# A change to a kernel

A Trainium2 kernel in Tile for eight cores. Each change is traced through the code before it is run; then its result is given, and at the end why.

## The inputs

From the reference program:

~~~python
D_MODEL = 2048
BATCH = 1
SEQ = 512
DEPTH = 1
MIX_WIDTH = D_MODEL
GLA_HEADS = 4
GLA_DV = MIX_WIDTH // 2 // GLA_HEADS
GLA_DK = GLA_DV // 2
GLA_RANK = 16
GLA_TAU = 16.0
GLA_CHUNK = 64
ATT_HEADS = 16
ATT_HD = (MIX_WIDTH - GLA_HEADS * GLA_DV) // ATT_HEADS
DILATED_PATTERNS = ((128, 1), (512, 4), (2048, 16))
PEER_NKEYS = 128
PEER_EXPERTS = PEER_NKEYS * PEER_NKEYS
PEER_HEADS = 8
PEER_TOPK = 16
PEER_DQ = 256
PEER_TOKEN_BLOCK = 64
EPS = 1e-6
NEG = -1e30
GLA_QK = GLA_HEADS * GLA_DK
GLA_V = GLA_HEADS * GLA_DV
ATT_W = ATT_HEADS * ATT_HD
IN_SPLITS = (GLA_QK, GLA_QK, GLA_V, GLA_V, GLA_RANK, GLA_RANK, ATT_W, ATT_W, ATT_W)
IN_WIDTH = sum(IN_SPLITS)
kernel_name = "hymba_gla_dilated_peer_encoder"
_drawn_inputs = setup_float32
def setup_float32(seed: int = 0) -> dict:
    key = jax.random.key(0)
    ks = jax.random.split(key, 20)
    nrm = lambda k, shape, scale: jax.random.normal(k, shape, jnp.float32) * scale
    L = DEPTH
    return {
        "x": nrm(ks[0], (BATCH, SEQ, D_MODEL), 1.0),
        "norm1_g": 1.0 + nrm(ks[1], (L, D_MODEL), 0.02),
        "w_in": nrm(ks[2], (L, D_MODEL, IN_WIDTH), D_MODEL ** -0.5),
        "gla_gate_up_f": nrm(ks[3], (L, GLA_RANK, GLA_QK), GLA_RANK ** -0.5),
        "gla_gate_bias_f": nrm(ks[4], (L, GLA_QK), 0.1),
        "gla_gate_up_b": nrm(ks[5], (L, GLA_RANK, GLA_QK), GLA_RANK ** -0.5),
        "gla_gate_bias_b": nrm(ks[6], (L, GLA_QK), 0.1),
        "gla_norm_g": 1.0 + nrm(ks[7], (L, GLA_DV), 0.02),
        "att_norm_g": 1.0 + nrm(ks[8], (L, ATT_W), 0.02),
        "w_out": nrm(ks[9], (L, MIX_WIDTH, D_MODEL), MIX_WIDTH ** -0.5),
        "norm2_g": 1.0 + nrm(ks[10], (L, D_MODEL), 0.02),
        "peer_w_q": nrm(ks[11], (L, D_MODEL, PEER_HEADS * PEER_DQ), D_MODEL ** -0.5),
        "peer_sub_keys": nrm(ks[12], (L, PEER_HEADS, 2, PEER_NKEYS, PEER_DQ // 2), (PEER_DQ // 2) ** -0.5),
        "peer_u": nrm(ks[13], (L, PEER_EXPERTS, D_MODEL), D_MODEL ** -0.5),
        "peer_v": nrm(ks[14], (L, PEER_EXPERTS, D_MODEL), 0.5),
        "final_norm_g": 1.0 + nrm(ks[15], (D_MODEL,), 0.02),
    }
def setup_float32(seed=0):
    import zlib
    import numpy as np
    out = dict(_drawn_inputs(seed))
    spreads = {}
    factors = {}
    for name, (base, spread) in spreads.items():
        noise = np.random.default_rng([zlib.crc32(name.encode()), seed]).standard_normal(out[name].shape)
        drawn = base * np.exp(spread * noise) if base else spread * noise
        out[name] = __import__('jax').numpy.asarray(drawn.astype(out[name].dtype))
    for name, factor in factors.items():
        out[name] = (out[name] * factor).astype(out[name].dtype)
    return out
def setup_inputs():
    return {k: jnp.asarray(v).astype(jnp.bfloat16) for k, v in setup_float32(0).items()}
~~~

## The kernel

This version passes the check below. Parts that the changes do not touch are left out, as marked.

~~~python
import contextlib
import numpy as np
import ml_dtypes
import concourse.bass as bass
from concourse import mybir
bf = mybir.dt.bfloat16
f32 = mybir.dt.float32
u32 = mybir.dt.uint32
i32 = mybir.dt.int32
ALU = mybir.AluOpType
ACT = mybir.ActivationFunctionType
AX = mybir.AxisListType
ALL8 = ("core_a", "core_b", "hbm")
GRP = [list(range(8))]
EPS = 1e-6
D, S, P = 2048, 512, 128
NG = 4
NJ = 16
ET = mybir.EngineType
SP, PE, ACTE, DVE, POOL = ET.SP, ET.PE, ET.Activation, ET.DVE, ET.Pool
def input_shard_spec():
    return {
# ... lines 23 to 33 left out
def _logc_rows():
    d = np.abs(np.arange(-511, 512))
    cnt = (d <= 64).astype(int) + ((d % 4 == 0) & (d <= 256)) + (d % 16 == 0)
    logc = np.where(cnt > 0, np.log(np.maximum(cnt, 1)), -1e30)
    idx = np.arange(896)[None, :] + 127 - np.arange(128)[:, None]
    return logc[idx].astype(np.float32)
def _slope_rows():
    slopes = (2.0 ** (-8.0 * np.arange(1, 17) / 16)).astype(np.float32)
    return np.repeat(-slopes.reshape(8, 1, 2), 128, axis=1).reshape(1024, 2).copy()
def _consts():
    p = np.arange(128)
    same = (p[:, None] // 64) == (p[None, :] // 64)
    mf = (same & (p[:, None] <= p[None, :])).astype(np.float32)
    mb = (same & (p[:, None] >= p[None, :])).astype(np.float32)
    ident = np.eye(128, dtype=np.float32)
    iota = np.tile(p[None, :].astype(np.float32), (128, 1))
    blk = ((p[:, None] % 16) == (p[None, :] % 16)).astype(np.float32)
    return np.concatenate([mf, mb, ident, iota, blk], axis=1)
def kernel(tc, ins, outs):
    nc = tc.nc
    out = outs[0]
    V, A, G, T = nc.vector, nc.scalar, nc.gpsimd, nc.tensor
# ... lines 56 to 59 left out
    hscr = nc.dram_tensor("hscr", [64, D], f32)
    ld = nc.sync.dma_start
# ... lines 62 to 68 left out
    KB = 1024
# ... lines 70 to 75 left out
    ):
        def at_(shape, dt, name, off):
            return ar.tile(shape, dt, name=name, offset=int(off * KB))
        UT, ut_pool = [], []
        def ut_load(rng):
            for i in rng:
                t = at_([P, 16, 128], bf, f"ut{i}", 16 + 4 * i) if i < 12 else ut_pool[0].tile([P, 16, 128], bf, name=f"ut{i}")
                nc.sync.dma_start_transpose(out=t[:], in_=ins["peer_u"][0, i * 128:(i + 1) * 128, :])
                UT.append(t)
        cst = cp.tile([P, 640], bf, name="cst")
        mf, mb, ident, iota = (cst[:, 128 * i:128 * (i + 1)] for i in range(4))
        ones = cp.tile([P, P], bf, name="ones")
        V.memset(ones[:], 1.0)
        epst = cp.tile([P, 1], f32, name="epst")
        V.memset(epst[:], EPS)
        onef = cp.tile([P, 1], f32, name="onef")
        V.memset(onef[:], 1.0)
        qsc = cp.tile([P, 1], f32, name="qsc")
        V.memset(qsc[:], float(np.log(128.0 ** -0.5)))
        mhalf = cp.tile([P, 1], f32, name="mhalf")
        V.memset(mhalf[:], -0.5)
        ebase = cp.tile([P, 1], f32, name="ebase")
        V.memset(ebase[:], float(np.e))
        idf = cp.tile([P, P], f32, name="idf")
        g1 = cp.tile([P, 16], bf, name="g1")
        g2 = cp.tile([P, 16], bf, name="g2")
        gng = cp.tile([P, 1], bf, name="gng")
        ang = cp.tile([P, 1], bf, name="ang")
        gup = cp.tile([P, 2, P], bf, name="gup")
        V.memset(gup[:], 0.0)
        gfin = cp.tile([P, 256], bf, name="gfin")
        skT = cp.tile([P, 1, 256], bf, name="skT")
        wq = ar2.tile([P, 16, 256], bf, name="wq", offset=0)
        xown = cp.tile([P, 16, 64], bf, name="xown")
        h = cp.tile([P, 16, 64], f32, name="h")
        warm = cp.tile([P, 512], bf, name="warm")
        R2 = cp.tile([P, 8, 64], f32, name="R2")
        R2f = R2[:].rearrange("p r t -> p (r t)")
        qT = cp.tile([P, 2, 2, S], bf, name="qT")
# ... lines 115 to 119 left out
        ):
# ... lines 121 to 133 left out
            def rows(a, b):
                return w_in[128 * a:128 * b].rearrange("(k p) n -> p k n", p=P)
            def load_qk(eng, a, b, off):
                for k in range(a, b):
                    eng.dma_start(out=w[:, k, 0:256].rearrange("p (t n) -> p t n", t=2),
                                  in_=w_in[128 * k:128 * (k + 1), 0:1024].rearrange("p (t n) -> p t n", t=2)[:, :, bass.ds(off, 128)])
            def load_v(eng, a, b, off):
                eng.dma_start(out=w[:, a:b, 288:416], in_=rows(a, b)[:, :, bass.ds(off + 1024, 128)])
                eng.dma_start(out=w[:, a:b, 416:544], in_=rows(a, b)[:, :, bass.ds(off + 5152, 128)])
# ... lines 143 to 155 left out
            def load_cols(dst, src):
                ld(out=dst, in_=w_in[:, bass.ds(src, 128)].rearrange("(k p) n -> p k n", p=P))
# ... lines 158 to 160 left out
            slope = p1.tile([P, 2], f32, name="slope")
# ... lines 162 to 173 left out
            def bank(tag, name=None, shape=None, dt=f32):
                return ps.tile(shape or [P, 512], dt, name=name or tag, tag=tag)
# ... lines 176 to 184 left out
            xg = [bigp.tile([P, 4, S], bf, name=f"xg{i}", tag="big") for i in range(4)]
            def xk(k):
                return xg[k // 4][:, k % 4, :]
            def ssq(n, xsum):
                T.matmul(b_ss[:], ones[:], xsum[:], start=n == 0, stop=n == 3)
# ... lines 190 to 225 left out
            wo_dma = []
            def proj(bk, wt, c0, k0, k1):
                for k in range(k0, k1):
                    T.matmul(bk[:], wt[:, k, c0:c0 + 128], xk(k), start=k == 0, stop=k == 15)
            wo = []
            for e in range(16):
                t = bigp.tile([P, D], bf, name=f"wo{e}", tag="big")
                wo_dma.append(ld(out=t[:], in_=ins["w_out"][0, e * 128:(e + 1) * 128, :]))
                if e >= 5:
                    tc.add_manual_dep(wo_dma[e].ins, wo_dma[e - 3].ins.name,
                                      mybir.DependencyInfo(mybir.DependencyClass.Sync, mybir.DependencyReason.DATA))
                wo.append(t)
            tb = p1.tile([P, 2, 896], f32, name="tb")
# ... lines 239 to 244 left out
            gd = p1.tile([P, S], bf, name="gd")
            G.memset(gd[:], 1.0)
            mask = p1.tile([P, 8, 64], bf, name="mask")
# ... lines 248 to 250 left out
            R1 = p1.tile([P, S], f32, name="R1")
# ... lines 252 to 258 left out
            q_s, k_s, aq, ak = (p1.tile([P, S], bf, name=n) for n in ("q_s", "k_s", "aq", "ak"))
            vv = p1.tile([P, 4, 256], bf, name="vv")
            V.tensor_tensor(out=k_s[:], in0=b_k[:], in1=R1[:], op=ALU.mult)
            proj(b_aq, wa, 0, 8, 16)
            def ls_abs(u):
                ab = p1.tile([P, S], f32, name="ab", bufs=2)
                V.tensor_scalar(out=ab[:], in0=u[:], scalar1=-30.0, scalar2=None, op0=ALU.max)
                return ab
            def ls_log(ab):
                A.activation(out=ab[:], in_=ab[:], func=ACT.Exp, scale=-1.0)
                A.activation(out=ab[:], in_=ab[:], func=ACT.Ln, bias=onef[:])
            def ls_out(u, ab, name):
                ls = p1.tile([P, S], f32, name=name)
                V.scalar_tensor_tensor(out=ls[:], in0=ab[:], scalar=-1.0, in1=u[:], op0=ALU.mult, op1=ALU.min)
                return ls
# ... lines 274 to 282 left out
            rt = p1.tile([P, 4], f32, name="rt")
            A.activation(out=rt[:], in_=b_rt[:, 0:4], func=ACT.Copy)
            def v_evict(i):
                bv = (b_v0, b_v1)[i // 2]
                A.activation(out=vv[:, i, :], in_=bv[:, (i % 2) * 256:(i % 2) * 256 + 256], func=ACT.Copy, scale=rt[:, i:i + 1])
# ... lines 288 to 290 left out
            for r in range(2):
# ... lines 292 to 294 left out
                c = p1.tile([P, S], f32, name=f"cs{r}")
# ... lines 296 to 302 left out
                e2 = p1.tile([P, S], bf, name=f"e2{r}")
                A.activation(out=e2[:], in_=c[:], func=ACT.Exp, scale=-1.0 / 16)
                dc = p1.tile([P, 8, 1], f32, name=f"dc{r}")
                A.activation(out=dc[:], in_=last, func=ACT.Exp, scale=1.0 / 16)
                e1 = p1.tile([P, S], bf, name=f"e1{r}")
# ... lines 308 to 310 left out
            def score(i, hh):
                bs = bank("b6" if hh == 0 else "b7", "bs")
                T.matmul(bs[:], aq[hh * 64:(hh + 1) * 64, i * 128:(i + 1) * 128], ak[hh * 64:(hh + 1) * 64, :], start=True, stop=True)
                return bs
            def tokview(ap):
                return ap.rearrange("p (g s j) -> p g s j", g=NG, s=8)
            def tokv(t):
                return t[:].rearrange("p s c (g j) -> p c g s j", j=NJ)
            def exchange(dst, src):
                with tc.collective(replica_groups=GRP, shared_outs=[dst[:]], sems=1) as cc:
                    (rs,) = cc.sems
                    inc = cc.remote_dma_broadcast_einops(dst[:], src[:], remote_sem=rs, rearrange="R p S c t -> S p R c t")
                    cc.wait_inc(rs, inc, acquire=[dst[:]])
            pT = [at_([P, 4, S], bf, f"pT{hh}", 20 + 4 * hh) for hh in range(2)]
            bss, zs_, prs_, dgs = {}, {}, {}, {}
            HH = (0, 1)
            def zz(i, hh):
                z = at_([P, S], f32, f"z{i}{hh}", (28, 30, 37, 39)[(2 * i + hh) % 4])
                nm = p1.tile([P, 1], f32, name="nm", bufs=4)
                off = 384 - 128 * i
                V.tensor_tensor_reduce(out=z[:], in0=bss[i, hh][:], in1=tb[:, hh, off:off + 512], scale=-1.0, scalar=3e38,
                                       op0=ALU.add, op1=ALU.min, accum_out=nm[:])
                zs_[i, hh] = z, nm
            def pp(i, hh):
                z, nm = zs_[i, hh]
                pr = at_([P, S], bf, f"pr{i}{hh}", 33 + (2 * i + hh) % 4)
                l = p1.tile([P, 1], f32, name="l", bufs=4)
                A.activation(out=pr[:], in_=z[:], func=ACT.Exp, scale=-1.0, bias=nm[:], accum_out=l[:])
                prs_[i, hh] = pr, l
            def ll(i, hh):
                pr, l = prs_[i, hh]
                V.reciprocal(out=l[:], in_=l[:])
                dg = p1.tile([P, P], bf, name="dg", bufs=4)
                V.tensor_scalar(out=dg[:], in0=ident, scalar1=l[:], scalar2=None, op0=ALU.mult)
                dgs[i, hh] = dg
            def tt(i, hh, fill=0):
                pr, dg = prs_[i, hh][0], dgs[i, hh]
                bt = bank("b0" if hh == 0 else "b1", "bt")
                for _ in range(fill):
                    T.matmul(bt[:], ones[:], warm[:], start=True, stop=True)
                for kb in range(4):
                    T.matmul(bt[:, kb * 128:(kb + 1) * 128], pr[:, kb * 128:(kb + 1) * 128], dg[:], start=True, stop=True)
                return bt
            def pt(i, hh, bt):
                o, b4 = pT[hh][:, :, i * 128:(i + 1) * 128], bt[:].rearrange("p (k q) -> p k q", k=4)
                if (i, hh) in ((1, 1), (3, 1)):
                    V.tensor_copy(out=o, in_=b4)
                else:
                    A.activation(out=o, in_=b4, func=ACT.Copy)
            def pv(i, o=None):
                sl = slice(i * 128, (i + 1) * 128)
                o = b_at[:, sl] if o is None else o
                for hh in range(2):
                    for kb in range(4):
                        T.matmul(o[hh * 64:(hh + 1) * 64], vv[:, kb, 128 + hh * 64:128 + (hh + 1) * 64], pT[hh][:, kb, sl],
                                 start=kb == 0, stop=kb == 3, skip_group_check=True)
            klT = []
            def kl_tr(r):
                klf = kls[r][:].rearrange("p n c -> p (n c)")
                for i in range(4):
                    T.transpose(bkl[:, 4 * r + i, :], klf[:, i * 128:(i + 1) * 128], ident)
            def kl_ev(r):
                kt = p1.tile([P, 4, 128], bf, name=f"klT{r}")
                A.activation(out=kt[:], in_=bkl[:, 4 * r:4 * r + 4, :], func=ACT.Copy)
                klT.append(kt)
            orders = [list(range(8)), list(range(7, -1, -1))]
            bks, sbs, cur, at_pos = [], [], [None, None], [0, 0]
            def kv(r):
                kt = klT[r]
                bk2 = [bank("b2" if r == 0 else "b4", f"bkv{r}0", [P, 4, 128]), bank("b3" if r == 0 else "b5", f"bkv{r}1", [P, 4, 128])]
                for n in orders[r][:7]:
                    ps_ = slice((n % 2) * 64, (n % 2) * 64 + 64)
                    T.matmul(bk2[n % 2][:, n // 2, :], kt[ps_, n // 2, :], vv[ps_, n // 2, 0:128], start=True, stop=True, skip_group_check=True)
                bks.append(bk2)
                sbs.append(at_([P, 8, 128], bf, f"sb{r}", 16 + 2 * r))
            def st(r, E):
                pos = at_pos[r]
# ... lines 388 to 390 left out
                nxt = p1.tile([P, 128], f32, name=f"st{r}", bufs=3)
                if cur[r] is None:
                    V.tensor_copy(out=nxt[:], in_=bk)
                else:
                    V.scalar_tensor_tensor(out=nxt[:], in0=cur[r][:], scalar=dec[r][:, n, :], in1=bk, op0=ALU.mult, op1=ALU.add)
                if E == "A":
                    A.activation(out=sbs[r][:, orders[r][pos + 1], :], in_=nxt[:], func=ACT.Copy)
                else:
                    G.tensor_copy(out=sbs[r][:, orders[r][pos + 1], :], in_=nxt[:])
                cur[r] = nxt
            kls, qd, kd, ba = [], [], [], []
            kd.append(p1.tile([P, S], bf, name="kd0"))
            kls.append(p1.tile([P, 8, 64], bf, name="kl0"))
            qd.append(p1.tile([P, S], bf, name="qd0"))
            kd.append(p1.tile([P, S], bf, name="kd1"))
            kls.append(p1.tile([P, 8, 64], bf, name="kl1"))
            qd.append(p1.tile([P, S], bf, name="qd1"))
            grs = p1.tile([P, S], f32, name="u", bufs=2)
            def k_dec(r):
                V.tensor_tensor(out=kd[r][:], in0=k_s[:], in1=e12[r][1][:], op=ALU.mult)
            def k_last(E, r):
                E.tensor_tensor(out=kls[r][:], in0=kd[r][:].rearrange("p (n c) -> p n c", c=64),
                                in1=dec[r][:].broadcast_to([P, 8, 64]), op=ALU.mult)
            def q_dec(r):
                V.tensor_tensor(out=qd[r][:], in0=q_s[:], in1=e12[r][0][:], op=ALU.mult)
            def inner(r):
                b_ = bank("b0" if r == 0 else "b7", f"ba{r}")
                for i in range(4):
                    sl = slice(i * 128, (i + 1) * 128)
                    T.matmul(b_[:, sl], kd[r][:, sl], qd[r][:, sl], start=True, stop=True)
                ba.append(b_)
            att = []
            def inner_mask(r):
                a_ = at_([P, 4, 128], bf, f"at{r}", (32, 41)[r])
                V.tensor_tensor(out=a_[:], in0=ba[r][:].rearrange("p (i c) -> p i c", i=4),
                                in1=(mf if r == 0 else mb).unsqueeze(1).broadcast_to([P, 4, 128]), op=ALU.mult)
                att.append(a_)
            def state(n, E):
                for _ in range(n):
                    st(0, E)
                    st(1, E)
            cnt = 0
            def after(x, y):
                tc.add_manual_dep(x.ins, y.ins.name, mybir.DependencyInfo(mybir.DependencyClass.Sync, mybir.DependencyReason.DATA))
            def warm_up(n):
                for _ in range(n):
                    T.matmul(b_wn[:], ones[:], warm[:], start=True, stop=True)
# ... lines 438 to 461 left out
            sgm = p1.tile([P, S], f32, name="sgm")
# ... lines 463 to 522 left out
            pp(3, 0)
            yg_last = A.activation(out=tokv(ygs)[:, 1], in_=tokview(b_so[:]), func=ACT.Copy)
            exchange(ygr, ygs)
            for e in (14, 15):
# ... lines 527 to 531 left out
            b_at = bank("b4", "b_at")
            pv(0)
            warm_up(1)
            pp(3, 1)
# ... lines 536 to 539 left out
            bt31 = tt(3, 1)
            pv(1)
            pt(3, 0, bt30)
            pv(2)
            rsd = p1.tile([P, 5, 64], f32, name="rsd")
            y2 = ygr[:].rearrange("p (a b) c t -> p a b c t", b=2)
            V.tensor_tensor(out=rsd[:, 0:4, :], in0=y2[:, :, 0, 1, :], in1=y2[:, :, 1, 1, :], op=ALU.add)
            pt(3, 1, bt31)
            A.activation(out=rsd[:, 0:4, :], in_=rsd[:, 0:4, :], func=ACT.Ln, scale=1.0 / 256, bias=epst[:])
            A.activation(out=rsd[:, 0:4, :], in_=rsd[:, 0:4, :], func=ACT.Exp, scale=-0.5)
            V.tensor_tensor(out=ysc[:, 0:8, :].rearrange("p (a b) t -> p a b t", b=2), in0=y2[:, :, :, 0, :],
                            in1=rsd[:, 0:4, :].unsqueeze(2).broadcast_to([P, 4, 2, 64]), op=ALU.mult)
            bh = [bank(t, f"bh{i}", [P, 2, 4, 64]) for i, t in enumerate(("b3", "b5", "b6", "b0"))]
            def h_gla(n0, n1):
                for e, dt_ in [(n // 16, n % 16) for n in range(n0, n1)]:
                    T.matmul(bh[dt_ // 4][:, 0, dt_ % 4, :], wo[e][:, dt_ * 128:(dt_ + 1) * 128], ysc[:, e, :],
                             start=e == 0 and dt_ % 4 == 0, stop=e == 7 and dt_ % 4 == 3, skip_group_check=True)
            sqa = at_([P, S], bf, "sqa", 43)
            b_sa = bank("b7", "b_sa")
            b_a3 = bank("b2", "b_a3", [P, 128])
            def att_out(g0, g1, src):
                sl = slice(g0 * 128, g1 * 128)
                A.activation(out=sqa[:, sl], in_=src, func=ACT.Square)
                V.tensor_scalar(out=tokv(yas)[:, 0, g0:g1], in0=src.rearrange("p (g s j) -> p g s j", s=8, j=NJ), scalar1=ang[:], scalar2=None, op0=ALU.mult)
                T.matmul(b_sa[:, sl], ones[:], sqa[:, sl], start=True, stop=True)
                return A.activation(out=tokv(yas)[:, 1, g0:g1], in_=tokview(b_sa[:])[:, g0:g1], func=ACT.Copy)
            warm_up(1)
            att_out(0, 3, b_at[:, 0:384])
            pv(3, b_a3[:])
            h_gla(0, 10)
            ya_last = att_out(3, 4, b_a3[:])
            exchange(yar, yas)
            h_gla(10, 128)
            wq3 = ins["peer_w_q"][0].rearrange("(k p) n -> p k n", p=P)
            ld(out=wq[:, 0:8], in_=wq3[:, 0:8])
            after(ld(out=wq[:, 8:16], in_=wq3[:, 8:16]), ya_last)
            ld(out=idf[:], in_=idf_d[:, :])
            V.tensor_reduce(out=rsd[:, 4, :], in_=yar[:, :, 1, :].rearrange("p r t -> p t r"), axis=AX.X, op=ALU.add)
            A.activation(out=rsd[:, 4, :], in_=rsd[:, 4, :], func=ACT.Ln, scale=1.0 / 1024, bias=epst[:])
            A.activation(out=rsd[:, 4, :], in_=rsd[:, 4, :], func=ACT.Exp, scale=-0.5)
            for qt in range(4):
                hs = slice(qt * 4, qt * 4 + 4)
                V.tensor_tensor(out=h[:, hs, :], in0=bh[qt][:, 0], in1=xown[:, hs, :], op=ALU.add)
            b_sh = bank("b1", "b_sh", [P, 64])
            bq = [bank("b2", "bq0"), bank("b4", "bq1")]
            def hk(k):
                return hq[k // 4][:, :, k % 4, :]
            def query(qt):
                for c in range(2):
                    for k in range(4 * qt, 4 * qt + 4):
                        T.matmul(bq[c][:], wq[:, k, c * 128:(c + 1) * 128], hk(k), start=k == 0, stop=k == 15)
            hrows = [at_([64, 512], f32, f"hrow{c}", 20 + 2 * c) for c in range(4)]
            def residual_rows(ps, c, bt=None):
                bt = bt or ps.tile([64, 512], f32, name="pg", tag="pg", bufs=2)
                for k in range(4):
                    T.transpose(bt[:, k * 128:(k + 1) * 128], h[:, c * 4 + k, :], idf[:])
                A.activation(out=hrows[c][:], in_=bt[:], func=ACT.Copy)
                nc.scalar.dma_start(out=hscr[:, c * 512:(c + 1) * 512], in_=hrows[c][:])
            incs = []
            with tc.collective(replica_groups=GRP, shared_outs=[t[:] for t in hq + [R2]], sems=5) as cc:
                for qt in range(4):
                    hs = slice(qt * 4, qt * 4 + 4)
                    for d4 in range(4):
                        dt_ = qt * 4 + d4
                        for e in range(8, 16):
                            T.matmul(bh[qt][:, 1, d4, :], wo[e][:, dt_ * 128:(dt_ + 1) * 128], yar[:, e - 8, 0, :],
                                     start=e == 8 and d4 == 0, stop=e == 15 and d4 == 3, skip_group_check=True)
                    ha = at_([P, 4, 64], f32, f"ha{qt}", 41 + qt % 2)
                    V.tensor_tensor(out=ha[:], in0=bh[qt][:, 1], in1=rsd[:, 4:5, :].broadcast_to([P, 4, 64]), op=ALU.mult)
                    V.tensor_tensor(out=h[:, hs, :], in0=h[:, hs, :], in1=ha[:], op=ALU.add)
                    A.activation(out=sqh[:, hs, :], in_=h[:, hs, :], func=ACT.Square)
                    V.tensor_tensor(out=hg[:, hs, :], in0=h[:, hs, :], in1=g2[:, hs].unsqueeze(2).broadcast_to([P, 4, 64]), op=ALU.mult)
                    incs.append(cc.remote_dma_broadcast_einops(hq[qt][:], hg[:, hs, :], remote_sem=cc.sems[qt], repeat="R p k t -> S p R k t"))
                for c, t in ((0, "b7"), (1, "b3")):
                    residual_rows(ps, c, bank(t, f"res{c}", [64, 512]))
                cc.wait_inc(cc.sems[0], incs[0], acquire=[hq[0][:]])
                query(0)
                for dt_ in range(16):
                    T.matmul(b_sh[:], ones[:], sqh[:, dt_, :], start=dt_ == 0, stop=dt_ == 15)
                rh = r2s[:]
                A.activation(out=rh, in_=b_sh[:], func=ACT.Ln, scale=1.0 / D, bias=epst[:])
                A.activation(out=rh, in_=rh, func=ACT.Exp, scale=-0.5)
                incs.append(cc.remote_dma_broadcast_einops(R2[:], r2s[:], remote_sem=cc.sems[4], repeat="R p t -> S p R t"))
                for qt, dst in enumerate(hq + [R2]):
                    if qt:
                        cc.wait_inc(cc.sems[qt], incs[qt], acquire=[dst[:]])
            for qt in range(1, 4):
                query(qt)
            for c in range(2):
                ag = p1.tile([P, 512], f32, name="u", bufs=2)
                V.tensor_tensor(out=ag[:], in0=bq[c][:], in1=R2f, op=ALU.mult)
                A.activation(out=qT[:, c, 0, :], in_=ag[:], func=ACT.Copy)
                V.tensor_tensor(out=qT[:, c, 1, :], in0=ag[:], in1=qT[:, c, 0, :], op=ALU.subtract)
            pin4.close()
            pin.close()
        with (
            tc.sbuf_pool(name="ph2", bufs=1, reuse_waits="tile") as p2,
            tc.psum_pool(name="ps2", bufs=2, reuse_waits="tile") as ps,
        ):
            Vt, v_dma = [], []
            pin.enter_context(tc.manual_schedule(engines={PE, SP}))
            ut_pool.append(p2)
            ut_load(range(0, 16))
            pin2 = contextlib.ExitStack()
            pin2.enter_context(tc.manual_schedule(engines={PE, SP, ACTE, DVE, POOL}))
            def v_load(rng):
                for i in rng:
                    t = bigp.tile([P, D], bf, name=f"v{i}", tag="big")
                    v_dma.append(ld(out=t[:], in_=ins["peer_v"][0, i * 128:(i + 1) * 128, :]))
                    if i >= 3:
                        after(v_dma[i], v_dma[i - 3])
                    Vt.append(t)
            gA = p2.tile([P, 16, 8, 64], bf, name="gA")
            Gr = []
            gelus = []
            def a_tile(i, k0=0, k1=16, ba=None, ev=True):
                ba = ba or ps.tile([P, 512], f32, name="pa", tag="pa", bufs=3)
                for k in range(k0, k1):
                    T.matmul(ba[:], UT[i][:, k, :], hk(k), start=k == 0, stop=k == 15)
                if k1 < 16:
                    return ba
                if ev:
                    a_ev(i, ba)
                return ba
            def a_ev(i, ba):
                ag = p2.tile([P, 512], f32, name="ag", bufs=2)
                V.tensor_tensor(out=ag[:], in0=ba[:], in1=R2f, op=ALU.mult)
                gelus.append(A.activation(out=gA[:, i].rearrange("p r t -> p (r t)"), in_=ag[:], func=ACT.Gelu))
            v16 = p2.tile([P, 4, 2, 16], f32, name="v16")
            si = p2.tile([P, 4, 2, 16], u32, name="si")
            tv = p2.tile([P, 4, 16], f32, name="tv")
            pos = p2.tile([P, 4, 16], u32, name="pos")
            key = {}
            def key_scores(i):
                bs = ps.tile([P, 2, 128], f32, name="pv", tag="pv", bufs=3)
                for c in range(2):
                    for lo in range(2):
                        T.matmul(bs[:, c, :], qT[:, c, lo, i * 128:(i + 1) * 128], skT[:, 0, c * 128:(c + 1) * 128], start=lo == 0, stop=lo == 1)
                key[i] = bs
            def top_keys(i):
                bs = key[i]
                s2 = p2.tile([P, 2, 128], f32, name="s2", bufs=2)
                for c in range(2):
                    V.max(out=v16[:, i, c, 0:8], in_=bs[:, c, :])
                    V.match_replace(out=s2[:, c, :], in_to_replace=v16[:, i, c, 0:8], in_values=bs[:, c, :], imm_value=-3e38)
                    V.max(out=v16[:, i, c, 8:16], in_=s2[:, c, :])
                cand = p2.tile([P, 16, 16], f32, name="cand", bufs=2)
                G.tensor_tensor(out=cand[:], in0=v16[:, i, 0, :].unsqueeze(2).broadcast_to([P, 16, 16]),
                                in1=v16[:, i, 1, :].unsqueeze(1).broadcast_to([P, 16, 16]), op=ALU.add)
                for c in range(2):
                    V.max_index(out=si[:, i, c, 0:8], in_max=v16[:, i, c, 0:8], in_values=bs[:, c, :])
                    V.max_index(out=si[:, i, c, 8:16], in_max=v16[:, i, c, 8:16], in_values=s2[:, c, :])
                key[i] = cand[:].rearrange("p a b -> p (a b)")
            def top_pairs(i):
                cf = key[i]
                cand2 = p2.tile([P, 256], f32, name="cand2", bufs=2)
                V.max(out=tv[:, i, 0:8], in_=cf)
                V.match_replace(out=cand2[:], in_to_replace=tv[:, i, 0:8], in_values=cf, imm_value=-3e38)
                V.max(out=tv[:, i, 8:16], in_=cand2[:])
                V.max_index(out=pos[:, i, 0:8], in_max=tv[:, i, 0:8], in_values=cf)
                V.max_index(out=pos[:, i, 8:16], in_max=tv[:, i, 8:16], in_values=cand2[:])
# ... lines 701 to 703 left out
            a_tile(0, 12, 16, acc[0], ev=False)
            acc[1] = a_tile(1, ev=False)
            top_keys(0)
            top_keys(1)
            a_ev(0, acc[0])
            residual_rows(ps, 2)
            key_scores(3)
            acc[2] = a_tile(2, ev=False)
            top_pairs(0)
            top_keys(2)
            a_ev(1, acc[1])
            residual_rows(ps, 3)
            acc[3] = a_tile(3, ev=False)
            top_pairs(1)
            a_ev(2, acc[2])
            top_keys(3)
            acc[4] = a_tile(4, ev=False)
            top_pairs(2)
            a_ev(3, acc[3])
            acc[5] = a_tile(5, ev=False)
            top_pairs(3)
            ge = p2.tile([P, 4, 16], f32, name="ge")
            V.tensor_tensor(out=ge[:], in0=tv[:], in1=tv[:, :, 0:1].broadcast_to([P, 4, 16]), op=ALU.subtract)
            A.activation(out=ge[:], in_=ge[:], func=ACT.Tanh, scale=0.5)
            sif = p2.tile([P, 4, 2, 16], bf, name="sif")
            V.tensor_copy(out=sif[:], in_=si[:])
            pij = p2.tile([P, 2, 4, 16], u32, name="pij")
            V.tensor_scalar(out=pij[:, 0], in0=pos[:], scalar1=4, scalar2=None, op0=ALU.logical_shift_right)
            V.tensor_scalar(out=pij[:, 1], in0=pos[:], scalar1=15, scalar2=None, op0=ALU.bitwise_and)
            pijf = p2.tile([P, 2, 4, 16], bf, name="pijf")
            V.tensor_copy(out=pijf[:], in_=pij[:])
            eqs = []
            def pair_mask(c):
                eq = ar2.tile([P, 64, 16], bf, name=f"eq{c}", offset=2 * c * KB)
                V.tensor_tensor(out=eq[:], in0=pijf[:, c].rearrange("p a k -> p (a k)").unsqueeze(2).broadcast_to([P, 64, 16]),
                                in1=iota[:, 0:16].unsqueeze(1).broadcast_to([P, 64, 16]), op=ALU.is_equal)
                eqs.append(eq)
            def pair_key(E, c):
                eq4 = eqs[c][:].rearrange("p (a k) b -> p a k b", a=4)
                E.tensor_tensor(out=eq4, in0=eq4, in1=sif[:, :, c, :].unsqueeze(2).broadcast_to([P, 4, 16, 16]), op=ALU.mult)
            def pair_max(c):
                V.tensor_reduce(out=pay[:, c].rearrange("p a k -> p (a k)"), in_=eqs[c][:], axis=AX.X, op=ALU.max)
            pay = p2.tile([P, 3, 4, 16], bf, name="pay")
            pair_mask(0)
# ... lines 748 to 750 left out
            gden = p2.tile([P, 4, 16], f32, name="gden")
            V.tensor_scalar(out=gden[:], in0=ge[:], scalar1=-1.0, scalar2=1.0, op0=ALU.mult, op1=ALU.add)
            V.reciprocal(out=gden[:], in_=gden[:])
            V.scalar_tensor_tensor(out=ge[:], in0=ge[:], scalar=1.0, in1=gden[:], op0=ALU.add, op1=ALU.mult)
            zs = p2.tile([P, 4, 1], f32, name="zs")
            V.tensor_reduce(out=zs[:, :, 0], in_=ge[:], axis=AX.X, op=ALU.add)
            V.reciprocal(out=zs[:], in_=zs[:])
            V.tensor_tensor(out=pay[:, 2], in0=ge[:], in1=zs[:].broadcast_to([P, 4, 16]), op=ALU.mult)
            pair_key(V, 1)
            pair_max(1)
# ... lines 761 to 763 left out
            psend = ar2.tile([16, 8, 3, 64], bf, name="psend", offset=4 * KB)
            for c in (2, 1, 0):
                bt = ps.tile([16, 512], bf, name="pv", tag="pv", bufs=3)
# ... lines 767 to 770 left out
            precv = p2.tile([P, 3, 64], bf, name="precv")
            with tc.collective(replica_groups=GRP, shared_outs=[precv[:]], sems=1) as cc:
                (rs,) = cc.sems
                inc = cc.remote_dma_broadcast_einops(precv[:], psend[:], remote_sem=rs, rearrange="R k S c t -> S (R k) c t")
                cc.wait_inc(rs, inc, acquire=[precv[:]])
            pgate = nc.dram_tensor("pgate", [1, 64], bf)
            ld(out=pgate[:, :], in_=precv[0:1, 0, :])
            v_load(range(0, 16))
            hres = p2.tile([P, NG, 4, 64], f32, name="hres")
            for q in range(8):
                for b in range(4):
                    ld(out=hres[16 * q:16 * (q + 1), :, b, :],
                       in_=hscr[:, b * 512 + q * 64:b * 512 + (q + 1) * 64].rearrange("(g j) f -> j g f", j=NJ))
            for q in range(8):
                ld(out=gfin[16 * q:16 * (q + 1), :].rearrange("p (b f) -> p b f", f=64),
                   in_=ins["final_norm_g"].rearrange("(b q f) -> q b f", q=8, f=64)[q:q + 1].broadcast_to([16, 4, 64]))
            precf = p2.tile([P, 3, 64], f32, name="precf")
            V.tensor_copy(out=precf[:], in_=precv[:])
            pin2.close()
            def g_chunk(g):
                gs = at_([P, 8, 16, NJ], bf, f"gs{g}", 32 + 4 * (g % 2))
                for jj in range(0, NJ, 4):
                    bg = ps.tile([P, 4, 128], f32, name="pg", tag="pg", bufs=2)
                    for t4 in range(4):
                        t = g * NJ + jj + t4
                        o1 = p2.tile([P, P], bf, name="o1", bufs=6)
                        o2 = p2.tile([P, P], bf, name="o2", bufs=6)
                        V.tensor_scalar(out=o1[:], in0=iota, scalar1=precf[:, 0, t:t + 1], scalar2=precf[:, 2, t:t + 1],
                                        op0=ALU.is_equal, op1=ALU.mult)
                        (G if t4 == 3 and (g == 0 or jj >= 8) else V).tensor_scalar(out=o2[:], in0=iota, scalar1=precf[:, 1, t:t + 1], scalar2=None, op0=ALU.is_equal)
                        T.matmul(bg[:, t4, :], o2[:], o1[:], start=True, stop=True)
                        yield
                    A.activation(out=gs[:, :, :, jj:jj + 4].rearrange("p s i t -> p t (s i)"), in_=bg[:], func=ACT.Copy)
                gr_ = at_([P, 8, 16, NJ], bf, f"gr{g}", 16 + 4 * g)
                with tc.collective(replica_groups=GRP, shared_outs=[gr_[:]], sems=1) as cc:
                    (rs,) = cc.sems
                    inc = cc.remote_dma_broadcast_einops(gr_[:], gs[:], remote_sem=rs, rearrange="R p S i t -> S p R i t")
                    cc.wait_inc(rs, inc, acquire=[gr_[:]])
                Gr.append(gr_)
            pin3 = contextlib.ExitStack()
            pin3.enter_context(tc.manual_schedule(engines={PE, SP, ACTE}))
# ... lines 812 to 825 left out
            tc.add_manual_dep(pre.ins, gelus[-1].ins.name,
                              mybir.DependencyInfo(mybir.DependencyClass.NoSync, mybir.DependencyReason.DATA))
            PART = "R (S j) (q f) -> S (q j) R f"
            ROWS = "R (q j) f -> S (R j) q f"
            def mult(o, a, b):
                V.tensor_tensor(out=o, in0=a, in1=b, op=ALU.mult)
            def add(o, a, b):
                V.tensor_tensor(out=o, in0=a, in1=b, op=ALU.add)
            def reduce_y(name, pr, offs, bsl, g, carry):
                n = bsl.stop - bsl.start
                t1 = at_([P, n, 4, 64], bf, "t" + name, offs[0])
                y = at_([P, n, 64], f32, "y" + name, offs[1])
                of = at_([P, n * 32 + 1], u32, "of" + name, offs[2])
                ysq = at_([P, n, 64], bf, "ysq" + name, offs[3])
                ofb, ss = of[:].bitcast(bf), of[:, n * 32:].bitcast(f32)
                add(t1[:], pr[:, :, 0:4], pr[:, :, 4:8])
                add(t1[:, :, 0:2], t1[:, :, 0:2], t1[:, :, 2:4])
                add(y[:], t1[:, :, 0], hres[:, g, bsl])
                add(y[:], y[:], t1[:, :, 1])
                V.tensor_tensor_reduce(out=ysq[:], in0=y[:], in1=y[:], scale=1.0, scalar=0.0 if carry is None else carry,
                                       op0=ALU.mult, op1=ALU.add, accum_out=ss)
                mult(ofb[:, 0:n * 64], y[:].rearrange("p b f -> p (b f)"), gfin[:, bsl.start * 64:bsl.stop * 64])
                return of, ss
            def rstd(part):
                rr = p2.tile([P, 1], f32, name="rr", bufs=2)
                V.tensor_reduce(out=rr[:], in_=part.bitcast(f32), axis=AX.XY, op=ALU.add)
                A.activation(out=rr[:], in_=rr[:], func=ACT.Ln, scale=1.0 / D, bias=epst[:])
                A.activation(out=rr[:], in_=rr[:], func=ACT.Exp, scale=-0.5)
                return rr
            def scaled(o, fin, n, rr):
                V.tensor_scalar(out=o, in0=fin[:, :, 0:32 * n].bitcast(bf).rearrange("p q (b f) -> p b q f", f=64), scalar1=rr[:], scalar2=None, op0=ALU.mult)
            Wgs = {}
            def gate_mult(g):
                Wgs[g] = at_([P, 16, 8, NJ], bf, f"Wg{g}", 40 + 4 * (g % 2))
                for i in range(0, 16, 4):
                    mult(Wgs[g][:, i:i + 4], gA[:, i:i + 4, :, g * NJ:(g + 1) * NJ], Gr[g][:, :, i:i + 4, :].rearrange("p r i j -> p i r j"))
            def expert_block(g, pb, db):
                bv = ps.tile([P, 512], f32, name="pv", tag="pv", bufs=3)
                for i in range(16):
                    T.matmul(bv[:], Wgs[g][:, i].rearrange("p r j -> p (r j)"), Vt[i][:, db * 512:(db + 1) * 512], start=i == 0, stop=i == 15)
                A.activation(out=pb[:, db * 512:(db + 1) * 512], in_=bv[:], func=ACT.Copy)
            def parts(cc, sem, pr, pb, b0, b1):
                inc = 0
                for b in range(b0, b1):
                    inc += cc.remote_dma_broadcast_einops(pr[:, b - b0], pb[:, b * 512:(b + 1) * 512], remote_sem=sem,
                                                          rearrange=PART, sizes={"f": 64, "j": 16})
                return inc
            prev = None
            gate_mult(0)
            gate_mult(1)
            for g in range(NG):
                o_ = g % 2
                pb = at_([P, D], bf, f"pb{g}", 48 + 4 * o_)
                for db in range(4):
                    expert_block(g, pb, db)
                    if db == 0 and g:
                        q = g - 1
                        if g < 3:
                            gate_mult(g + 1)
                        of, _ = reduce_y(str(q), prev, (62, 16 + q % 2, 18 + q % 2, 20), slice(0, 4), q, None)
                        fin = at_([P, 8, 129], u32, f"fin{q}", 8 + 4.25 * (q % 2))
                        with tc.collective(replica_groups=GRP, shared_outs=[fin[:]], sems=1) as cc:
                            (rs,) = cc.sems
                            inc = cc.remote_dma_broadcast_einops(fin[:], of[:], remote_sem=rs, repeat=ROWS, sizes={"q": 8})
                            cc.wait_inc(rs, inc, acquire=[fin[:]])
                    if db == 1 and g:
                        rr = rstd(fin[:, :, 128:129])
                        fo = at_([P, 4, 8, 64], bf, f"fo{q}", 56)
                        scaled(fo[:], fin, 4, rr)
                        ld(out=out[0, q * 128:(q + 1) * 128, :], in_=fo[:].rearrange("p b q f -> p (b q f)"))
                    if db == 2 and g == 3:
                        prA = at_([P, 3, 8, 64], bf, "prA", 4)
                        with tc.collective(replica_groups=GRP, shared_outs=[prA[:]], sems=1) as cc:
                            (rs,) = cc.sems
                            inc = parts(cc, rs, prA, pb, 0, 3)
                            cc.wait_inc(rs, inc, acquire=[prA[:]])
                        ofA, ssA = reduce_y("A", prA, (62, 16, 18, 20), slice(0, 3), g, None)
                if g < 3:
                    prev = at_([P, 4, 8, 64], bf, f"prv{g}", 4 * o_)
                    with tc.collective(replica_groups=GRP, shared_outs=[prev[:]], sems=1) as cc:
                        (rs,) = cc.sems
                        inc = parts(cc, rs, prev, pb, 0, 4)
                        cc.wait_inc(rs, inc, acquire=[prev[:]])
            prB = at_([P, 1, 8, 64], bf, "prB", 7)
            finA = at_([P, 8, 97], u32, "finA", 12.25)
            finB = at_([P, 8, 33], u32, "finB", 60)
            with tc.collective(replica_groups=GRP, shared_outs=[prB[:], finA[:]], sems=2) as cc:
                s0, s1 = cc.sems
                inc0 = parts(cc, s0, prB, pb, 3, 4)
                inc1 = cc.remote_dma_broadcast_einops(finA[:, :, 0:96], ofA[:, 0:96], remote_sem=s1, repeat=ROWS, sizes={"q": 8})
                cc.wait_inc(s0, inc0, acquire=[prB[:]])
                cc.wait_inc(s1, inc1, acquire=[finA[:]])
            ofB, _ = reduce_y("B", prB, (22, 17, 19, 21), slice(3, 4), 3, ssA)
            with tc.collective(replica_groups=GRP, shared_outs=[finB[:]], sems=1) as cc:
                (rs,) = cc.sems
                inc = cc.remote_dma_broadcast_einops(finB[:], ofB[:], remote_sem=rs, repeat=ROWS, sizes={"q": 8})
                cc.wait_inc(rs, inc, acquire=[finB[:]])
            rr = rstd(finB[:, :, 32:33])
            foA = at_([P, 3, 8, 64], bf, "foA", 56)
            foB = at_([P, 8, 64], bf, "foB", 59)
            scaled(foA[:], finA, 3, rr)
            A.activation(out=foB[:], in_=finB[:, :, 0:32].bitcast(bf), func=ACT.Copy, scale=rr[:])
            ld(out=out[0, 384:512, 0:1536], in_=foA[:].rearrange("p b q f -> p (b q f)"))
            nc.scalar.dma_start(out=out[0, 384:512, 1536:2048], in_=foB[:].rearrange("p q f -> p (q f)"))
            pin3.close()
            pin.close()
~~~

## The check

Each version is built for the chip and then run in the instruction-level simulator with its race detector on. The run must end, and the outputs must be finite and agree with the reference within bounds. A version can fail by a data race, a semaphore race, a deadlock, NaN or inf, wrong values, a read of memory that it has not written, or a refusal by the build. The simulator fills memory that was never written with NaN and refuses most reads of bytes that still belong to an earlier tile. Tile gives a tile its slot at its first write; tiles of one tag take their slots in the order in which the code first writes them, while other ready work may be reordered; a deadlock over slots is found when the kernel is built.

## Change 1, to the kernel above

~~~diff
--- before.py
+++ after.py
@@ -588,12 +588,13 @@
                 for c in range(2):
                     for k in range(4 * qt, 4 * qt + 4):
                         T.matmul(bq[c][:], wq[:, k, c * 128:(c + 1) * 128], hk(k), start=k == 0, stop=k == 15)
-            hrows = [at_([64, 512], f32, f"hrow{c}", 20 + 2 * c) for c in range(4)]
+            hrows = [at_([64, 512], f32, f"hrow{c}", 45 + 2 * c) for c in range(4)]
             def residual_rows(ps, c, bt=None):
                 bt = bt or ps.tile([64, 512], f32, name="pg", tag="pg", bufs=2)
                 for k in range(4):
                     T.transpose(bt[:, k * 128:(k + 1) * 128], h[:, c * 4 + k, :], idf[:])
                 A.activation(out=hrows[c][:], in_=bt[:], func=ACT.Copy)
+            def residual_store(c):
                 nc.scalar.dma_start(out=hscr[:, c * 512:(c + 1) * 512], in_=hrows[c][:])
             incs = []
             with tc.collective(replica_groups=GRP, shared_outs=[t[:] for t in hq + [R2]], sems=5) as cc:
@@ -639,7 +640,7 @@
             Vt, v_dma = [], []
             pin.enter_context(tc.manual_schedule(engines={PE, SP}))
             ut_pool.append(p2)
-            ut_load(range(0, 16))
+            ut_load(range(0, 7))
             pin2 = contextlib.ExitStack()
             pin2.enter_context(tc.manual_schedule(engines={PE, SP, ACTE, DVE, POOL}))
             def v_load(rng):
@@ -707,12 +708,16 @@
             top_keys(1)
             a_ev(0, acc[0])
             residual_rows(ps, 2)
+            for c in range(3):
+                residual_store(c)
             key_scores(3)
             acc[2] = a_tile(2, ev=False)
             top_pairs(0)
             top_keys(2)
             a_ev(1, acc[1])
             residual_rows(ps, 3)
+            residual_store(3)
+            ut_load(range(7, 16))
             acc[3] = a_tile(3, ev=False)
             top_pairs(1)
             a_ev(2, acc[2])
@@ -777,10 +782,19 @@
             ld(out=pgate[:, :], in_=precv[0:1, 0, :])
             v_load(range(0, 16))
             hres = p2.tile([P, NG, 4, 64], f32, name="hres")
+            hresB = p2.tile([P, 2, 32], f32, name="hresB")
+            nhalf = p2.tile([P, 1], f32, name="nhalf")
+            G.memset(nhalf[:], -0.5)
+            gfinB = p2.tile([P, 64], bf, name="gfinB")
             for q in range(8):
                 for b in range(4):
                     ld(out=hres[16 * q:16 * (q + 1), :, b, :],
                        in_=hscr[:, b * 512 + q * 64:b * 512 + (q + 1) * 64].rearrange("(g j) f -> j g f", j=NJ))
+            for q in range(8):
+                ld(out=hresB[16 * q:16 * (q + 1)],
+                   in_=hscr[48:64, 1536:2048].rearrange("j (h q f) -> q j h f", h=2, q=8)[q])
+                ld(out=gfinB[16 * q:16 * (q + 1), :].rearrange("p (b f) -> p b f", f=32),
+                   in_=ins["final_norm_g"][1536:2048].rearrange("(b q f) -> q b f", q=8, f=32)[q:q + 1].broadcast_to([16, 2, 32]))
             for q in range(8):
                 ld(out=gfin[16 * q:16 * (q + 1), :].rearrange("p (b f) -> p b f", f=64),
                    in_=ins["final_norm_g"].rearrange("(b q f) -> q b f", q=8, f=64)[q:q + 1].broadcast_to([16, 4, 64]))
@@ -842,14 +856,14 @@
                 add(t1[:, :, 0:2], t1[:, :, 0:2], t1[:, :, 2:4])
                 add(y[:], t1[:, :, 0], hres[:, g, bsl])
                 add(y[:], y[:], t1[:, :, 1])
-                V.tensor_tensor_reduce(out=ysq[:], in0=y[:], in1=y[:], scale=1.0, scalar=0.0 if carry is None else carry,
+                V.tensor_tensor_reduce(out=ysq[:], in0=y[:], in1=y[:], scale=1.0 / D, scalar=0.0 if carry is None else carry,
                                        op0=ALU.mult, op1=ALU.add, accum_out=ss)
                 mult(ofb[:, 0:n * 64], y[:].rearrange("p b f -> p (b f)"), gfin[:, bsl.start * 64:bsl.stop * 64])
                 return of, ss
             def rstd(part):
                 rr = p2.tile([P, 1], f32, name="rr", bufs=2)
                 V.tensor_reduce(out=rr[:], in_=part.bitcast(f32), axis=AX.XY, op=ALU.add)
-                A.activation(out=rr[:], in_=rr[:], func=ACT.Ln, scale=1.0 / D, bias=epst[:])
+                A.activation(out=rr[:], in_=rr[:], func=ACT.Ln, bias=epst[:])
                 A.activation(out=rr[:], in_=rr[:], func=ACT.Exp, scale=-0.5)
                 return rr
             def scaled(o, fin, n, rr):
@@ -864,6 +878,12 @@
                 for i in range(16):
                     T.matmul(bv[:], Wgs[g][:, i].rearrange("p r j -> p (r j)"), Vt[i][:, db * 512:(db + 1) * 512], start=i == 0, stop=i == 15)
                 A.activation(out=pb[:, db * 512:(db + 1) * 512], in_=bv[:], func=ACT.Copy)
+            def last_block(pb, hf):
+                bv = ps.tile([P, 256], f32, name="pv", tag="pv", bufs=3)
+                c0 = 1536 + hf * 256
+                for i in range(16):
+                    T.matmul(bv[:], Wgs[3][:, i].rearrange("p r j -> p (r j)"), Vt[i][:, c0:c0 + 256], start=i == 0, stop=i == 15)
+                A.activation(out=pb[:, c0:c0 + 256], in_=bv[:], func=ACT.Copy)
             def parts(cc, sem, pr, pb, b0, b1):
                 inc = 0
                 for b in range(b0, b1):
@@ -877,6 +897,8 @@
                 o_ = g % 2
                 pb = at_([P, D], bf, f"pb{g}", 48 + 4 * o_)
                 for db in range(4):
+                    if g == 3 and db == 3:
+                        break
                     expert_block(g, pb, db)
                     if db == 0 and g:
                         q = g - 1
@@ -899,33 +921,55 @@
                             (rs,) = cc.sems
                             inc = parts(cc, rs, prA, pb, 0, 3)
                             cc.wait_inc(rs, inc, acquire=[prA[:]])
-                        ofA, ssA = reduce_y("A", prA, (62, 16, 18, 20), slice(0, 3), g, None)
+                        ofA, ssA = reduce_y("A", prA, (62, 16, 18, 20), slice(0, 3), g, EPS / 8)
                 if g < 3:
                     prev = at_([P, 4, 8, 64], bf, f"prv{g}", 4 * o_)
                     with tc.collective(replica_groups=GRP, shared_outs=[prev[:]], sems=1) as cc:
                         (rs,) = cc.sems
                         inc = parts(cc, rs, prev, pb, 0, 4)
                         cc.wait_inc(rs, inc, acquire=[prev[:]])
-            prB = at_([P, 1, 8, 64], bf, "prB", 7)
+            last_block(pb, 0)
+            last_block(pb, 1)
+            prB = [at_([P, 8, 32], bf, f"prB{hf}", 7 + hf / 2) for hf in range(2)]
             finA = at_([P, 8, 97], u32, "finA", 12.25)
             finB = at_([P, 8, 33], u32, "finB", 60)
-            with tc.collective(replica_groups=GRP, shared_outs=[prB[:], finA[:]], sems=2) as cc:
-                s0, s1 = cc.sems
-                inc0 = parts(cc, s0, prB, pb, 3, 4)
-                inc1 = cc.remote_dma_broadcast_einops(finA[:, :, 0:96], ofA[:, 0:96], remote_sem=s1, repeat=ROWS, sizes={"q": 8})
-                cc.wait_inc(s0, inc0, acquire=[prB[:]])
-                cc.wait_inc(s1, inc1, acquire=[finA[:]])
-            ofB, _ = reduce_y("B", prB, (22, 17, 19, 21), slice(3, 4), 3, ssA)
+            ofB = at_([P, 33], u32, "ofB", 19)
+            ofBb, ssB = ofB[:].bitcast(bf), [at_([P, 1], f32, "ssB0", 19.5)[:], ofB[:, 32:].bitcast(f32)]
+            yB = at_([P, 2, 32], f32, "yB", 17)
+            ysqB = at_([P, 32], bf, "ysqB", 21)
+            def reduce_half(hf, carry):
+                y = yB[:, hf]
+                V.tensor_reduce(out=y, in_=prB[hf][:].rearrange("p r f -> p f r"), axis=AX.X, op=ALU.add)
+                add(y, y, hresB[:, hf])
+                V.tensor_tensor_reduce(out=ysqB[:], in0=y, in1=y, scale=1.0 / D, scalar=carry,
+                                       op0=ALU.mult, op1=ALU.add, accum_out=ssB[hf])
+                mult(ofBb[:, hf * 32:hf * 32 + 32], y, gfinB[:, hf * 32:hf * 32 + 32])
+            with tc.collective(replica_groups=GRP, shared_outs=[prB[0][:], prB[1][:], finA[:]], sems=3) as cc:
+                incs = []
+                for hf in range(2):
+                    incs.append(cc.remote_dma_broadcast_einops(prB[hf][:], pb[:, 1536 + hf * 256:1792 + hf * 256], remote_sem=cc.sems[hf],
+                                                               rearrange=PART, sizes={"f": 32, "j": 16}))
+                inc1 = cc.remote_dma_broadcast_einops(finA[:, :, 0:96], ofA[:, 0:96], remote_sem=cc.sems[2], repeat=ROWS, sizes={"q": 8})
+                cc.wait_inc(cc.sems[0], incs[0], acquire=[prB[0][:]])
+                reduce_half(0, ssA)
+                cc.wait_inc(cc.sems[1], incs[1], acquire=[prB[1][:]])
+                reduce_half(1, ssB[0])
+                cc.wait_inc(cc.sems[2], inc1, acquire=[finA[:]])
             with tc.collective(replica_groups=GRP, shared_outs=[finB[:]], sems=1) as cc:
                 (rs,) = cc.sems
                 inc = cc.remote_dma_broadcast_einops(finB[:], ofB[:], remote_sem=rs, repeat=ROWS, sizes={"q": 8})
                 cc.wait_inc(rs, inc, acquire=[finB[:]])
-            rr = rstd(finB[:, :, 32:33])
+            rr = p2.tile([P, 1], f32, name="rr", bufs=2)
+            V.tensor_reduce(out=rr[:], in_=finB[:, :, 32:33].bitcast(f32), axis=AX.XY, op=ALU.add)
+            G.tensor_tensor(out=rr[:], in0=rr[:], in1=nhalf[:], op=ALU.pow)
             foA = at_([P, 3, 8, 64], bf, "foA", 56)
-            foB = at_([P, 8, 64], bf, "foB", 59)
-            scaled(foA[:], finA, 3, rr)
-            A.activation(out=foB[:], in_=finB[:, :, 0:32].bitcast(bf), func=ACT.Copy, scale=rr[:])
-            ld(out=out[0, 384:512, 0:1536], in_=foA[:].rearrange("p b q f -> p (b q f)"))
-            nc.scalar.dma_start(out=out[0, 384:512, 1536:2048], in_=foB[:].rearrange("p q f -> p (q f)"))
+            foB = at_([P, 512], bf, "foB", 59)
+            A.activation(out=foB[:].rearrange("p (h q f) -> p q h f", h=2, q=8), in_=finB[:, :, 0:32].bitcast(bf).rearrange("p q (h f) -> p q h f", h=2),
+                         func=ACT.Copy, scale=rr[:])
+            nc.scalar.dma_start(out=out[0, 384:512, 1536:2048], in_=foB[:])
+            fA = finA[:, :, 0:96].bitcast(bf).rearrange("p q (b f) -> p b q f", f=64)
+            for lo, hi in ((0, 1), (1, 3)):
+                V.tensor_scalar(out=foA[:, lo:hi], in0=fA[:, lo:hi], scalar1=rr[:], scalar2=None, op0=ALU.mult)
+                ld(out=out[0, 384:512, lo * 512:hi * 512], in_=foA[:, lo:hi].rearrange("p b q f -> p (b q f)"))
             pin3.close()
             pin.close()
~~~

### Trace

1. The diff, in order.
   - `hrows` moves from `20 + 2 * c` to `45 + 2 * c`, and the store to `hscr` becomes `residual_store`.
   - `ut_load(range(0, 16))` becomes 0..6, with 7..15 issued after `residual_store(3)`.
   - Pool `p2` gains `hresB`, `nhalf` and `gfinB`, with loads on SP.
   - `scale=1.0 / D` moves from `rstd` into `tensor_tensor_reduce`.
   - `last_block` (tag `pv`) replaces `expert_block(3, pb, 3)`, and a `break` is added.
   - `ofA` carries `EPS / 8`.
   - `prB` becomes two tiles. `ofB`, `ssB0`, `yB` and `ysqB` take offsets 19, 19.5, 17 and 21. The collective has three semaphores.
   - The last `rr` uses `G.tensor_tensor` with `pow`. `foB` is flat, and `foA` leaves in two pieces.

2. Do the new `hrows` collide with `UT`? A row is 512 × 4 = 2 KiB, so they cover 45-47, 47-49, 49-51 and 51-53 KiB. `UT` i lies at 16 + 4i: `ut0`..`ut6` fill 16-44, below 45. `ut7` (44-48), `ut8` (48-52) and `ut9` (52-56) overlap the rows, but are written only by `ut_load(range(7, 16))`, which stands after all four stores. The SP transposes therefore wait on the stores' completion. Those stores sit on the ACT queue behind their own copies, and nothing they need comes from `ut7` or later. No cycle.

3. Who held 45-53 before? `sqa` ends at 44, `ha` at 43, `at1` at 42. Other occupants (`hg`, `sqh`, `ygs`) may be in lines left out. Any such tile delays the ACT copy until its readers finish. Those readers are issued without needing that copy, so the printed order shows no cycle.

4. Is a late `UT` tile read too early? `a_tile(0)` to `a_tile(5)` read `UT[0..5]`, all in the first load. The list grows 0..6 and then 7..15, so indices stay right. Printed calls end at 5; later ones are left out, and the late load now precedes `acc[3]`. The transposes are issued from SP only, and the next printed collective (`psend`) follows. The Trainium skill's page on debugging hangs warns of crossbar transposes beside remote writes; Tile serializes transposes against collectives and remote sends, which covers the moved transposes.

5. Delayed stores: `hscr` columns 0-1535 are stored after `residual_rows(ps, 2)`, and 1536-2047 after row 3. Each reads `hrows[c]` after its ACT copy. `hres` and `hresB` read `hscr` on SP later, behind `pgate`, which needs the whole routing chain. `hresB` takes rows 48..63, which are g = 3 under `(g j)`, and `[q]` gives [16, 2, 32], matching its destination. Its column is 1536 + 256h + 32q + f. `gfinB` splits 512 into b = 2, q = 8, f = 32, giving the same map. All eight q fill 128 partitions before use.

6. Scaling: in `zz`, `scale=-1.0` with `min` yields the minimum of the negated sum, so scale applies before the reduction. Thus `ss` is now Σy²/D. For q = 0..2 the seed is 0 and `Ln` adds `epst`, equal to the old formula. For g = 3 each partition is seeded with EPS/8, and eight q values are summed in `finB[:, :, 32:33]`, giving the mean plus EPS. Correct.

7. `last_block`: g = 3 runs db 0, 1, 2 and breaks before db 3; the `prA` block at db 2 has run. Columns 1536-1791 and 1792-2047 are then computed, 256 fp32 each (1 KiB, within a bank), `start` at i = 0, `stop` at 15. `pv` rotates three slots and each is evicted by ACT. `pb` is fully written before its sends.

8. Arena bytes for the tail: `prA` is 3072 bytes, 4-7. `prB[0]` and `prB[1]` are 8 × 32 × 2 = 512 bytes at 7 and 7.5. `yA` is 768 bytes at 16; `yB` is 256 at 17. `ofA` is 388 at 18; `ofB` is 132 at 19; `ssB0` is 4 at 19.5. `ysqA` is 384 at 20; `ysqB` is 64 at 21. `of1` ran 516 bytes from 19, touching 19.5 by 4 bytes, but its broadcast had completed with `fin1`. Live tiles are disjoint; older ones are ordered by release.

9. Semaphores: `cc.sems[0]`, `[1]` and `[2]` each receive one broadcast's count and are waited for that count. `reduce_half(0, ssA)` follows the acquisition of `prB[0]`; `reduce_half(1, ssB[0])` follows that of `prB[1]`. Could DVE work between waits stall a peer? All three sends are issued before the first wait and read only `pb` and `ofA`, so no peer's send in this collective depends on these reductions. Rebinding `incs` is harmless, as the earlier collective is finished.

10. Reduction: `PART` with f = 32 puts partition (q j), source R, and 32 values into `prB[hf]`. `tensor_reduce` over r gives 32 fp32 values, then the residual is added. The first accumulation writes `ssB0`; the second, seeded by it, writes `ofB` column 32 while the products fill bf16 elements 0-63. Every byte of `ofB` is written before its broadcast. `ssA` is column 96 of `ofA`, outside the sent 0:96, and nobody reads column 96 of `finA`.

11. Can Pool take the `pow`? Operands are [P, 1] fp32 in SBUF, with `nhalf` set by a Pool memset long before; no PSUM is involved. The Trainium skill does not say whether Pool has `pow`. `mhalf` and `ebase` hint at such use in lines left out, which settles nothing. DVE writes `rr` before Pool, and Pool before ACT and DVE; Tile orders these across engines. Mean plus EPS is positive, so no NaN arises.

12. Output: `foB` as `p q h f` matches `finB`'s bf16 pairs (h f), so column 256h + 32q + f agrees with step 5. `foA` pieces go to 0-511 and 512-1535, disjoint from `foB`'s 1536-2047. `foA` occupies 56-59, `foB` 59-60, `finB` from 60: no overlap. `p2` grows by about 390 bytes before padding; its total cannot be formed from printed lines.

13. No printed step leads to a failure. The riskiest new access is the late `UT` load over the bytes of `hrows`, closed by `ut_load(range(7, 16))` following `residual_store(3)`. Remaining doubt is the Pool `pow`, hidden arena occupants and space. The forecast is a pass.

Verdict before the run: it passes the check (chance of passing: 79 in 100).

### Result

The version passed the check.

## Why change 1 passed

A near version deadlocked:

~~~text
concourse.bass_interp.DeadlockException: Deadlock detected!
Tile ut1_1341 (needed by I-1342, InstDmaTransposeAnt from kernel.py::83) is waiting for a slot of tag 'offset=20480 bytes=4096 bufs=1 align_bytes=32' of pool 'arena' (bufs=1); live tiles on the bytes of that tag's free slots: hrow0_1093, hrow1_1094.
If tiles on the same bytes must be live at the same time, give one of them other bytes, for example with offset= or a larger ring window.
Core 0, ins I-1344, InstDmaTransposeAnt from kernel.py::83 deadlocked waiting for instruction I-1342, InstDmaTransposeAnt from kernel.py::83 to start in instruction I-1344
[cut]
~~~

From that version to this one:

~~~diff
--- before.py
+++ after.py
@@ -589,5 +589,5 @@
                     for k in range(4 * qt, 4 * qt + 4):
                         T.matmul(bq[c][:], wq[:, k, c * 128:(c + 1) * 128], hk(k), start=k == 0, stop=k == 15)
-            hrows = [at_([64, 512], f32, f"hrow{c}", 20 + 2 * c) for c in range(4)]
+            hrows = [at_([64, 512], f32, f"hrow{c}", 45 + 2 * c) for c in range(4)]
             def residual_rows(ps, c, bt=None):
                 bt = bt or ps.tile([64, 512], f32, name="pg", tag="pg", bufs=2)
@@ -641,5 +641,5 @@
             pin.enter_context(tc.manual_schedule(engines={PE, SP}))
             ut_pool.append(p2)
-            ut_load(range(0, 16))
+            ut_load(range(0, 7))
             pin2 = contextlib.ExitStack()
             pin2.enter_context(tc.manual_schedule(engines={PE, SP, ACTE, DVE, POOL}))
@@ -718,4 +718,5 @@
             residual_rows(ps, 3)
             residual_store(3)
+            ut_load(range(7, 16))
             acc[3] = a_tile(3, ev=False)
             top_pairs(1)
~~~

The order in which arena bytes pass from `hrows` to `UT` could most easily have broken. Change 1 moves the stores of rows 0 and 1 behind `residual_rows(ps, 2)`, so those tiles stay live longer.

In the near version `hrow0` and `hrow1` lay at 20-22 and 22-24 KiB, the bytes of `ut1` (16 + 4 = 20 to 24). The message says `ut1` waits on live `hrow0` and `hrow1`. The message is cut there, and the printed code closes the cycle. `a_tile(1, ev=False)` needs `ut1`, and the transposes of `residual_rows(ps, 2)` follow it on PE, which is pinned. The ACT copy needs those transposes. `residual_store(0)` and `residual_store(1)`, which free the rows, stand after that copy on ACT, which is pinned there too. I-1344, a later transpose, waits for I-1342 to start.

The passing version puts rows at 45-53 KiB. `ut_load(range(0, 7))` covers only 16-44, so no early tile needs their bytes. `ut7` to `ut9` overlap the rows, but `ut_load(range(7, 16))` comes after `residual_store(3)`, and the row stores need none of them.

In the original kernel the store stood inside `residual_rows`, so rows 0 and 1 were released in the first phase. The deciding rule, that a tile waits for live tiles on its bytes, comes from the message.

On a chip. No chip run of this version is shown, and a pass in the simulator leaves that open.

The trace in hindsight. The forecast was right. Step 2 decided it: rows at 45-53, early `UT` ending at 44, and the overlapping load placed after the stores.

Step 8 is false where it says the `of1` "broadcast had completed with `fin1`". The count on `fin` covers pushes arriving at this core, not this core's pushes to its peers; reuse rests on Tile's release of `of1`. Its 516 bytes and 4-byte touch of 19.5 KiB recount correctly.

Step 7 is too wide where it says `pb` is "fully written before its sends": that holds for the two `prB` sends, while the `prA` send at db 2 stands before `last_block` writes columns 1536-2047 and reads only columns 0-1535.

Step 3 rested on left-out occupants, and step 11 left open whether Pool has `pow`. The result settles the build's acceptance of `pow`, the arena and `p2` space, and the late `UT` load in the simulator only.

To carry over. When a store that frees a fixed-offset tile is moved later, list every tile sharing its bytes and check whether anything ahead of that store on its queue, or ahead of what it waits for on another pinned queue, needs one of those tiles. Then move the bytes clear of the tiles needed ahead of the store, and issue any load that still overlaps after the store.
